# A change to a kernel

A Trainium2 kernel in raw Bass. Each change is traced through the code before it is run; then its result is given, and at the end why.

## The inputs

From the reference program:

~~~python
D_MODEL = 1024
BATCH = 1
SEQ = 128
DEPTH = 2
DEC_BATCH = 1
DEC_SEQ = 1024
PAST_LEN = 256
GRID_W = 64
HG_HEADS = 4
HG_DK = 64
HG_DV = 64
HG_QK = HG_HEADS * HG_DK
HG_W = HG_HEADS * HG_DV
DA_HEADS = 4
DA_DQK = 64
DA_DV = 2 * DA_DQK
DA_QK = 2 * DA_HEADS * DA_DQK
DA_W = DA_HEADS * DA_DV
HY_W = D_MODEL - HG_W - DA_W
HY_ORDER = 2
HY_SHORT = 3
HY_POS_EMB = 33
HY_HIDDEN = 64
HY_SHORT_DECAY_PCT = 0.3
HY_LONG_DECAY_PCT = 1.5
HY_TARGET = 1e-2
N_EXPERTS = 16
EC_CAPACITY_FACTOR = 2
D_FF_EXPERT = 1024
N_MOD = 6
CHUNK = 32
Q_BLOCK = 128
ROPE_BASE = 10000.0
NORM_EPS = 1e-6
IN_SIZES = (HG_QK, HG_QK, HG_QK, HG_W, HG_W, DA_QK, DA_QK, DA_W, (HY_ORDER + 1) * HY_W)
D_IN = 3 * HG_QK + 2 * HG_W + 2 * DA_QK + DA_W + (HY_ORDER + 1) * HY_W
kernel_name = 'hybrid_diffusion_step'
F32 = jnp.float32
~~~

The reference program's inputs, by name, type and shape:

~~~text
x_prompt: float32 [1, 128, 1024]
x_sample: float32 [1, 1024, 1024]
c: float32 [1, 1024]
cache_diff_k: float32 [1, 2, 4, 2, 256, 64]
cache_diff_v: float32 [1, 2, 4, 256, 128]
state_hgrn: float32 [1, 2, 2, 4, 64, 64]
c_ctx: float32 [1024]
norm_g: float32 [2, 2, 1024]
final_norm_g: float32 [1024]
w_mod: float32 [2, 1024, 6144]
b_mod: float32 [2, 6144]
w_in: float32 [2, 1024, 3584]
w_out: float32 [2, 1024, 1024]
hgrn_lb_logits: float32 [2, 2, 256]
hgrn_norm_g: float32 [2, 64]
diff_lambda: float32 [2, 4, 64]
diff_subln_g: float32 [2, 128]
hy_conv_w: float32 [2, 3, 768]
hy_conv_b: float32 [2, 768]
hy_filt_w1: float32 [2, 33, 64]
hy_filt_b1: float32 [2, 64]
hy_filt_w2: float32 [2, 64, 64]
hy_filt_b2: float32 [2, 64]
hy_filt_w3: float32 [2, 64, 1024]
hy_filt_freq: float32 [2, 2, 64]
hy_skip: float32 [2, 2, 256]
w_router: float32 [2, 1024, 16]
w_gate: float32 [2, 16, 1024, 1024]
w_up: float32 [2, 16, 1024, 1024]
w_down: float32 [2, 16, 1024, 1024]
~~~

## The kernel

This version passes the check below. Parts that the changes do not touch are left out, as marked.

~~~python
import math
from contextlib import ExitStack, contextmanager
import numpy as np
import concourse.bass as bass
from concourse import mybir
F32 = mybir.dt.float32
U32 = mybir.dt.uint32
I32 = mybir.dt.int32
ALU = mybir.AluOpType
ACT = mybir.ActivationFunctionType
AX = mybir.AxisListType
P = 128
# ... lines 13 to 15 left out
TOK = LAT + CTX
NT = TOK // P
# ... lines 18 to 23 left out
DQ = 64
# ... lines 25 to 28 left out
E = 16
# ... lines 30 to 34 left out
LEVELS = [64, 32, 16, 8, 4, 2, 1]
# ... lines 36 to 51 left out
        if i + 1 == len(numbers) or numbers[i + 1] != n + 1:
            nc.sync.sem_clear(range(numbers[first], n + 1))
            first = i + 1
@contextmanager
def stage(nc, m, *names):
    with ExitStack() as ctx:
        sems = {n: ctx.enter_context(nc.semaphore(f"{n}_{m.turn % 2}")) for n in names if n[:3] != "sw_"}
        sems.update({n: m.sw_sems[n] for n in names if n[:3] == "sw_"})
        soft = [n for n in names if n[:3] == "sw_"]
        clear(nc, m.used)
        m.held.close()
        with nc.Block(no_gpsimd_drain=not soft) as block:
            yield block, sems
        if soft:
            nc.gpsimd.dma_reset()
            nc.all_engine_barrier()
        m.used = [s.num for s in sems.values()]
        m.turn += 1
        m.held = ctx.pop_all()
W_ORDER = [1, 2, 0, 3, 11, 12, 13, 9, 10, 4, 5, 6, 7, 8]
TOK_BLOCKS = (3, 4, 9, 10)
def projection_pieces():
    out = []
    for slot, b in enumerate(W_ORDER):
        if b in TOK_BLOCKS:
            out += [(slot, b, 0, t) for t in range(NT)]
        else:
            out += [(slot, b, jj, q) for jj in range(2) for q in range(TOK // TC)]
    return out
PIECES = projection_pieces()
def end_of(b, jj=1):
    return max(p for p, x in enumerate(PIECES) if x[1] == b and x[2] <= jj) + 1
def w_in_block(m, l, slot):
    return m.d["w_in"][l].rearrange("(k p) (b n) -> b p k n", p=P, n=256)[W_ORDER[slot]]
def project_and_recur(nc, m, l):
    lb = m.lb
    NL = len(LEVELS) + 2
    HG_NAMES = ("loaded", "dve_small", "act_small", "softplus_x", "logsig", "keys_made", "diff", "softplus_d", "act_step",
                "gate_step", "scanned", "state_loaded", "rest", "from_a", "from_rest", "queries", "keys", "transposed",
                "keys_taken", "decay", "update", "chained", "s_stored", "s_cleared", "mask_loaded", "att_cleared",
                "span", "cleared", "weight", "operand", "plain", "scores", "placed", "out_done", "out_taken", "g_loaded",
                "step", "root", "out_ready", "hg_turned", "hg_kept")
    PR_NAMES = ("w_loaded0", "w_loaded1", "done", "taken", "hy_stored0", "hy_stored1", "av_stored0", "av_stored1",
                "av_stored2", "av_stored3")
    AT_NAMES = ("tables_loaded", "keys_loaded", "values_loaded", "lambda_loaded", "shuffled", "turned", "kept",
                "k_turned", "k_taken", "kv_stored", "lam_step", "lam_exp", "roped")
    T1 = [m.qe[:, i] for i in range(4)]
    T2 = [m.ke_t.rearrange("p c i n -> p (c i n)")[:, i * TOK:(i + 1) * TOK] for i in range(4)]
    T3 = [m.A.rearrange("p i c n -> p (i c n)")[:, i * TOK:(i + 1) * TOK] for i in range(4)]
    f = [m.fk[:, i] for i in range(4)]
    steps = [[(0, n), (1, LT - 1 - n)] for n in range(LT - 1)] + [[(0, LT), (1, LT)]]
    seq = []
    for ct in range(2):
        seq += [(ct, d, lev) for d in range(2) for lev in range(len(LEVELS))]
        seq += [(ct, 1, lev) for lev in range(len(LEVELS), NL)]
    ops = [sum(lev < len(LEVELS) for _, _, lev in seq[:n + 1]) for n in range(len(seq))]
    NS = len(seq)
    FIRST_HY = end_of(3)
    AT_LEVELS = FIRST_HY + 10
    with_piece = [n for n in range(NS) if n % 4 != 3 or n in (15, 31)]
    assert len(with_piece) == end_of(10) - AT_LEVELS
    def A(i, off):
        return m.A[:, i, :, off:off + P]
    def end(i):
        return m.A[:, i, :, P:P + 1].to_broadcast([P, NT, P])
    def tiles(x):
        return x.rearrange("p (c t) -> p c t", t=P)
# ... lines 119 to 126 stand in the diff
    with stage(nc, m, *HG_NAMES, *PR_NAMES, *AT_NAMES) as (block, s):
        @block.sync
        def _(sp):
            sp.dma_start(lb[:, 0:8], m.d["lb_logits"]).then_inc(s["loaded"], 16)
            sp.dma_start(m.lay[:, :], m.d["layer_const"][l].partition_broadcast(P)).then_inc(s["loaded"], 16)
            sp.dma_start(m.lamv[:, :], m.d["diff_lambda"][l].partition_broadcast(P)).then_inc(s["lambda_loaded"], 16)
            sp.dma_start(m.mask[:, :, :, :], m.d["hg_mask"]).then_inc(s["mask_loaded"], 16)
            sp.dma_start(m.hg_gain[:, :], m.d["hgrn_norm_g"][l].partition_broadcast(P)).then_inc(s["g_loaded"], 16)
            sp.wait_ge(s["s_cleared"], 1)
            for d in range(2):
                for ct in range(2):
                    for hh in range(2):
                        r, cols = slice(hh * DQ, (hh + 1) * DQ), slice(hh * DQ, (hh + 1) * DQ)
                        sp.dma_start(m.S[d][r, ct, 0 if d == 0 else LT - 1, cols], m.d["state"][l, d, ct, r, :])\
                            .then_inc(s["state_loaded"], 16)
            def load_w(slot):
                if slot < len(W_ORDER):
                    sp.wait_ge(s["done"], end_of(W_ORDER[slot - 2]))
                    sp.dma_start(m.Wr[:, slot % 2], w_in_block(m, l, slot)).then_inc(s[f"w_loaded{slot % 2}"], 16)
            for slot, b in enumerate(W_ORDER):
                if b >= 11:
                    for jj in range(2):
                        i = (b - 11) * 2 + jj
                        sp.wait_ge(s["taken"], end_of(b, jj))
                        sp.dma_start(m.zhy_dram[i * P:(i + 1) * P, :], m.zstage[:, i % 2])\
                            .then_inc(s[f"hy_stored{i % 2}"], 16)
                if b in (9, 10):
                    for t in range(NT):
                        n = (b - 9) * NT + t
                        sp.wait_ge(s["taken"], end_of(b) - NT + t + 1)
                        sp.dma_start(m.av_dram[t * P:(t + 1) * P, (b - 9) * 256:(b - 8) * 256], m.tstage[:, n % 4])\
                            .then_inc(s[f"av_stored{n % 4}"], 16)
                if b == 10:
                    sp.wait_ge(s["chained"], 8 * len(steps))
                    for d in range(2):
                        for ct in range(2):
                            for hh in range(2):
                                r = slice(hh * DQ, (hh + 1) * DQ)
                                sp.dma_start(m.o["s"][l, d, 2 * ct + hh], m.S[d][r, ct, LT, r])\
                                    .then_inc(s["s_stored"], 16)
                load_w(slot + 2)
                if b == 4:
                    sp.wait_ge(s["out_taken"], 6)
                    sp.dma_start(m.cos[:, :], m.d["rope_cos"]).then_inc(s["tables_loaded"], 16)
                    sp.dma_start(m.sin[:, :], m.d["rope_sin"]).then_inc(s["tables_loaded"], 16)
                    for j in range(2):
                        for h in range(HEADS):
                            sp.dma_start(m.kraw[:, j, h, :].rearrange("p (m d) -> p m d", d=DQ),
                                         m.d["cache_k"][l, h, :, j * P:(j + 1) * P, :].rearrange("m t d -> t m d"))\
                                .then_inc(s["keys_loaded"], 16)
                    for j in range(2):
                        sp.dma_start(m.vctx[:, j], m.d["cache_v"][l, :, j * P:(j + 1) * P, :].rearrange("h t v -> t h v"))\
                            .then_inc(s["values_loaded"], 16)
                    for n in range(4):
                        sp.wait_ge(s[f"av_stored{n}"], 16 * ((2 * NT - n + 3) // 4))
                    sp.dma_start(m.av[:, :, :], m.av_dram.rearrange("(t p) v -> p t v", p=P))\
                        .then_inc(s["values_loaded"], 16)
                    sp.wait_ge(s["values_loaded"], 48)
                    sp.dma_start(m.o["v"][l].rearrange("h t v -> t h v"),
                                 m.av[:, LT, :].rearrange("p (h v) -> p h v", v=DV)).then_inc(s["kv_stored"], 16)
            for i in range(2):
                sp.wait_ge(s[f"hy_stored{i}"], 48)
            sp.wait_ge(s["s_stored"], 128)
            sp.wait_ge(s["k_taken"], 3)
            for h in range(HEADS):
                sp.dma_start(m.o["k"][l, h].rearrange("m t d -> t m d"),
                             m.kout[:, h].rearrange("p (m d) -> p m d", d=DQ)).then_inc(s["kv_stored"], 16)
            sp.wait_ge(s["kv_stored"], 16 * (HEADS + 1))
        @block.gpsimd
        def _(pool):
# ... lines 197 to 203 stand in the diff
            for ct in range(2):
                nc.gpsimd.memset(m.att[:, ct], 0.0).then_inc(s["att_cleared"], 1)
            pool.wait_ge(s["tables_loaded"], 32)
            for i in range(8):
                pool.wait_ge(s["shuffled"], i + 1)
                x = m.aqk[:, i, 0:LAT]
                nc.gpsimd.tensor_tensor(x, x, m.cos[:, :], ALU.mult).then_inc(s["kept"], 1)
        @block.tensor
        def _(pe):
            order = iter(range(len(PIECES)))
            def piece():
                p = next(order)
                slot, b, jj, q = PIECES[p]
                if slot >= 2:
                    pe.wait_ge(s[f"w_loaded{slot % 2}"], 16 * (slot // 2))
                if p >= 2:
                    pe.wait_ge(s["taken"], p - 1)
                at = (6 + p % 2) * 512
                for k in range(KD):
                    if b in TOK_BLOCKS:
                        last = nc.tensor.matmul(m.ps[:, at:at + 256], m.hT[:, k, q * P:(q + 1) * P],
                                                m.Wr[:, slot % 2, k, :], start=(k == 0), stop=(k == KD - 1))
                    else:
                        last = nc.tensor.matmul(m.ps[:, at:at + TC], m.Wr[:, slot % 2, k, jj * P:(jj + 1) * P],
                                                m.hT[:, k, q * TC:(q + 1) * TC], start=(k == 0), stop=(k == KD - 1))
                last.then_inc(s["done"], 1)
            def turn_keys(i):
                pe.wait_ge(s["keys"], i + 1)
                if i >= 2:
                    pe.wait_ge(s["keys_taken"], i - 1)
                src = (m.E if i < 2 else m.X)[:, i % 2]
                for ch in range(NT):
                    at = (i % 2) * 1536 + ch * P
                    last = nc.tensor.transpose(m.ps[:, at:at + P], src[:, ch * P:(ch + 1) * P], m.ident[:, :])
                last.then_inc(s["transposed"], 1)
            def state_updates():
                pe.wait_ge(s["keys_taken"], 4)
                for n, pair in enumerate(steps):
                    for d, ch in pair:
                        for ct in range(2):
                            i = 2 * d + ct
                            at = (n * 4 + i) * DQ
                            for hh in range(2):
                                h = 2 * ct + hh
                                last = nc.tensor.matmul(m.ps[hh * DQ:(hh + 1) * DQ, at:at + DQ],
                                                        m.ke_t[:, ch, i, hh * DQ:(hh + 1) * DQ],
                                                        m.hi[:, ch, h * DQ:(h + 1) * DQ], start=True, stop=True)
                    last.then_inc(s["update"], 1)
            def level_scores(n):
                ct, d, lev = seq[n]
                if n == 0:
                    pe.wait_ge(s["chained"], 8 * len(steps))
                if n >= 2:
                    pe.wait_ge(s["placed"], n - 1)
                if n == NL + len(LEVELS):
                    pe.wait_ge(s["out_taken"], 3)
                if lev < len(LEVELS):
                    pe.wait_ge(s["operand"], ops[n])
                else:
# ... lines 263 to 273 stand in the diff
                for ch in range(NT):
                    at = ch * P
                    if ch < LT:
                        for dd in range(2):
                            nc.tensor.matmul(m.ps[:, at:at + P], m.qe[:, 2 * dd + ct, ch * P:(ch + 1) * P],
                                             m.S[dd][:, ct, ch, :], start=(dd == 0), stop=False)
                    for hh in range(2):
                        h = 2 * ct + hh
                        last = nc.tensor.matmul(m.ps[:, at + hh * DQ:at + (hh + 1) * DQ], m.att[:, ct, hh, ch, :],
                                                m.hi[:, ch, h * DQ:(h + 1) * DQ], start=(ch == LT),
                                                stop=(hh == 1 or ch == LT))
                    if ch % 4 == 3 or ch == NT - 1:
                        last.then_inc(s["out_done"], 1)
            for _ in range(FIRST_HY + 2):
                piece()
            for i in range(4):
                turn_keys(i)
                piece()
            piece()
            state_updates()
            for _ in range(3):
                piece()
            for n in range(NS):
                level_scores(n)
                if n in with_piece:
                    piece()
                if n in (NS // 2 - 1, NS - 1):
                    recurrent_out(n // (NS // 2))
            for _ in range(end_of(6) - end_of(10)):
                piece()
            pe.wait_ge(s["keys_loaded"], 16 * 8)
            pe.wait_ge(s["out_taken"], 6)
            for j in range(2):
                for h in range(HEADS):
                    last = nc.tensor.transpose(m.ps[:, j * 512 + h * P:j * 512 + (h + 1) * P], m.kraw[:, j, h, :],
                                               m.ident[:, :])
                last.then_inc(s["k_turned"], 1)
            for _ in range(len(PIECES) - end_of(6)):
                piece()
            pe.wait_ge(s["out_ready"], 1)
            for ct in range(2):
                if ct == 1:
                    pe.wait_ge(s["k_taken"], 2)
                for t in range(NT):
                    at = (1 - ct) * 1536 + t * P
                    last = nc.tensor.transpose(m.ps[:, at:at + P], m.o_sb[:, t, ct * P:(ct + 1) * P], m.ident[:, :])
                last.then_inc(s["hg_turned"], 1)
            pe.wait_ge(s["taken"], len(PIECES))
            for h in range(HEADS):
                last = nc.tensor.transpose(m.ps[:, 3072 + h * P:3072 + (h + 1) * P], m.aqk[:, 4 + h, LAT:TOK],
# ... lines 324 to 326 left out
        def _(act):
            c = Count(s["act_step"])
            order = iter(range(len(PIECES)))
            def evict():
# ... lines 331 to 333 left out
                at, cols = (6 + p % 2) * 512, slice(q * TC, (q + 1) * TC)
                func, scale = ACT.Copy, 1.0
                if b in (1, 2):
                    out = m.fk[:, (b - 1) * 2 + jj, cols]
                elif b == 0:
                    out = m.hq[:, jj, cols]
# ... lines 340 to 353 left out
                else:
                    if b == 5 and jj == 0 and q == 0:
                        act.wait_ge(s["s_stored"], 128)
                    out, scale = m.aqk[:, (b - 5) * 2 + jj, cols], DQ ** -0.5 if b < 7 else 1.0
# ... lines 358 to 395 left out
                    evict()
            for _ in range(5):
                evict()
            def take(i):
                act.wait_ge(s["transposed"], i + 1)
                nc.scalar.activation(m.ke_t[:, :, i, :],
                                     m.ps[:, (i % 2) * 1536:(i % 2) * 1536 + TOK].rearrange("p (c n) -> p c n", n=P),
                                     ACT.Copy).then_inc(s["keys_taken"], 1)
            for i in range(4):
                if i == 2:
                    evict()
                    evict()
                if i >= 2:
                    take(i - 2)
                    evict()
                    act.wait_ge(s["queries"], i - 1)
                act.wait_ge(s["scanned"], i + 1)
                nc.scalar.activation(tiles(m.X[:, i % 2, 0:TOK]), A(i, 1 if i < 2 else 0), ACT.Exp)\
                    .then_inc(s["from_a"], 1)
                if i < 2:
                    evict()
                act.wait_ge(s["rest"], i + 1)
                nc.scalar.activation(m.E[:, i % 2, 0:TOK], m.E[:, i % 2, 0:TOK], ACT.Exp)\
                    .then_inc(s["from_rest"], 1)
                if i < 2:
                    evict()
            nc.scalar.activation(m.dec[:, :, :], m.A[:, :, :, P], ACT.Exp).then_inc(s["decay"], 1)
            take(2)
            evict()
            take(3)
            def weight(n):
                if n >= NS:
                    return
                ct, d, lev = seq[n]
                if lev < len(LEVELS):
                    act.wait_ge(s["span"], ops[n])
                    nc.scalar.activation(m.E[:, n % 2, 0:TOK], m.E[:, n % 2, 0:TOK], ACT.Exp)\
# ... lines 433 to 445 stand in the diff
                    act.wait_ge(s["out_done"], 3 * ct + g + 1)
                    at = c0 * P
                    nc.scalar.activation(m.o_sb[:, c0:c0 + nch, ct * P:(ct + 1) * P],
                                         m.ps[:, at:at + nch * P].rearrange("p (c n) -> p c n", n=P), ACT.Copy)\
                        .then_inc(s["out_taken"], 1)
            weight(0)
            weight(1)
            for _ in range(AT_LEVELS - FIRST_HY - 5):
                evict()
            for n in range(NS):
                weight(n + 2)
                if n in with_piece:
                    evict()
                if n in (NS // 2 - 1, NS - 1):
                    take_out(n // (NS // 2))
            for _ in range(NT):
                evict()
            act.wait_ge(s["step"], 3)
            nc.scalar.activation(m.small[:, 0:n_rows], m.small[:, 0:n_rows], ACT.Sqrt).then_inc(s["root"], 1)
            for _ in range(end_of(6) - end_of(4)):
                evict()
            for j in range(2):
                act.wait_ge(s["k_turned"], j + 1)
                nc.scalar.activation(m.kctx[:, :, j * P:(j + 1) * P],
                                     m.ps[:, j * 512:(j + 1) * 512].rearrange("p (h n) -> p h n", n=P), ACT.Copy)\
                    .then_inc(s["k_taken"], 1)
            for _ in range(len(PIECES) - end_of(6)):
                evict()
            for ct in range(2):
                act.wait_ge(s["hg_turned"], ct + 1)
                at = (1 - ct) * 1536
                nc.scalar.activation(m.oT[:, ct], m.ps[:, at:at + TOK], ACT.Copy)
            act.wait_ge(s["k_turned"], 3)
            nc.scalar.activation(m.kout[:, :, :], m.ps[:, 3072:3584].rearrange("p (h n) -> p h n", n=P), ACT.Copy)\
                .then_inc(s["k_taken"], 1)
        @block.vector
        def _(dve):
# ... lines 483 to 522 left out
            for i in range(4):
                dve.wait_ge(s["gate_step"], 4 + i + 1)
                for ch in range(NT):
                    last = nc.vector.tensor_tensor_scan(m.A[:, i, ch, 1:], m.ones[:, :], m.A[:, i, ch, 1:], 0.0,
                                                        ALU.mult, ALU.add)
                last.then_inc(s["scanned"], 1)
            for i in range(4):
                if i >= 2:
                    dve.wait_ge(s["transposed"], i - 1)
                    dve.wait_ge(s["queries"], i - 1)
# ... lines 533 to 535 left out
                wq, wk = (m.X, m.E) if i < 2 else (m.E, m.X)
                dve.wait_ge(s["from_a"], i + 1)
                dve.wait_ge(s["from_rest"], i + 1)
                nc.vector.tensor_tensor(m.qe[:, i], m.hq[:, i % 2], wq[:, i % 2, 0:TOK], ALU.mult)\
                    .then_inc(s["queries"], 1)
                nc.vector.tensor_tensor(wk[:, i % 2, 0:TOK], f[i], wk[:, i % 2, 0:TOK], ALU.mult)\
                    .then_inc(s["keys"], 1)
            def span(n):
                if n >= NS:
                    return
                ct, d, lev = seq[n]
                if lev >= len(LEVELS):
                    return
                i, h, b = 2 * d + ct, LEVELS[lev], n % 2
                if n >= 2:
                    dve.wait_ge(s["operand"], ops[n - 2])
                a = m.A[:, i]
                nb = P // (2 * h)
                lo, hi = halves(m.E[:, b, 0:TOK], h)
                mid = a[:, :, 0:P].rearrange("p c (b w) -> p c b w", w=2 * h)[:, :, :, h:h + 1]\
                    .to_broadcast([P, NT, nb, h])
                shift = 1 if d == 0 else 0
                w = a[:, :, shift:shift + P].rearrange("p c (b two j) -> p c b two j", two=2, j=h)
                left, right = w[:, :, :, 0, :], w[:, :, :, 1, :]
                nc.vector.tensor_tensor(lo, mid, left, ALU.subtract)
                nc.vector.tensor_tensor(hi, right, mid, ALU.subtract).then_inc(s["span"], 1)
            def operands(n):
                if n >= NS:
                    return
                ct, d, lev = seq[n]
                if lev >= len(LEVELS):
                    return
                i, h, b = 2 * d + ct, LEVELS[lev], n % 2
                if n >= 2:
                    dve.wait_ge(s["scores"], n - 1)
                lo, hi = halves(m.E[:, b, 0:TOK], h)
                dve.wait_ge(s["weight"], ops[n])
                xlo, xhi = halves(m.X[:, b, 0:TOK], h)
                qlo, qhi = halves(m.hq[:, ct], h)
# ... lines 575 to 584 stand in the diff
                if (d, lev) == (0, 0):
                    dve.wait_ge(s["att_cleared"], ct + 1)
                else:
# ... lines 588 to 594 stand in the diff
                msk = msk.unsqueeze(1).unsqueeze(1).to_broadcast([P, 2, NT, 64 // h, h])
                nc.vector.copy_predicated(out, msk, dat).then_inc(s["placed"], 1)
            dve.wait_ge(s["queries"], 4)
            span(0)
            span(1)
            dve.wait_ge(s["state_loaded"], 128)
            dve.wait_ge(s["decay"], 1)
            dve.wait_ge(s["update"], len(steps))
            for n, pair in enumerate(steps):
                for d, ch in pair:
                    for ct in range(2):
                        i = 2 * d + ct
                        if n and ch != LT:
                            dve.wait_ge(s["chained"], 8 * (n - 1) + 2 * i + 2)
                        for hh in range(2):
                            r = slice(hh * DQ, (hh + 1) * DQ)
                            u = m.ps[r, (n * 4 + i) * DQ:(n * 4 + i + 1) * DQ]
                            if ch == LT:
                                nc.vector.tensor_copy(m.S[d][r, ct, ch, r], u).then_inc(s["chained"], 1)
                            else:
                                nxt = ch + 1 if d == 0 else ch - 1
                                nc.vector.scalar_tensor_tensor(m.S[d][r, ct, nxt, r], m.S[d][r, ct, ch, r],
                                                               m.dec[r, i, ch:ch + 1], u, ALU.mult, ALU.add)\
                                    .then_inc(s["chained"], 1)
            dve.wait_ge(s["mask_loaded"], 16)
            dve.wait_ge(s["cleared"], 1)
            operands(0)
            for n in range(NS):
                span(n + 2)
                operands(n + 1)
                place(n)
            c = Count(s["step"])
            dve.wait_ge(s["out_taken"], 6)
            c.then_wait(dve, nc.vector.tensor_tensor(m.hsq[:, :, :], m.o_sb[:, :, :], m.o_sb[:, :, :], ALU.mult))
            c.then_wait(dve, nc.vector.tensor_reduce(sm, m.hsq.rearrange("p c (h v) -> p c h v", v=DQ), AX.X, ALU.add))
            c.then_wait(dve, nc.vector.tensor_scalar(m.small[:, 0:n_rows], m.small[:, 0:n_rows], 1.0 / DQ, EPS, ALU.mult,
                                                     ALU.add))
            dve.wait_ge(s["root"], 1)
            c.then_wait(dve, nc.vector.reciprocal(m.small[:, 0:n_rows], m.small[:, 0:n_rows]))
            c.then_wait(dve, nc.vector.tensor_tensor(o4, o4, sm.unsqueeze(3).to_broadcast([P, NT, HEADS, DQ]),
                                                     ALU.mult))
            dve.wait_ge(s["g_loaded"], 16)
            c.then_wait(dve, nc.vector.tensor_tensor(o4, o4, m.hg_gain[:, :].unsqueeze(1).unsqueeze(1)
                                                     .to_broadcast([P, NT, HEADS, DQ]), ALU.mult))
# ... lines 639 to 652 left out
def conv_weights(m, j, both=False):
# ... lines 654 to 658 left out
def attention(nc, m, l):
# ... lines 660 to 678 left out
    with stage(nc, m, "spectra_loaded", "z_loaded0", "z_loaded1", "z_loaded2", "centred", "tapped", "scores0", "scores1", "scores2", "step", "peak", "probs0", "probs1", "probs2", "ratio", "combined",
# ... lines 680 to 691 left out
        def _(pe):
            def score(n, g):
                if n >= (n_late if g else NJ):
                    return
                qt, h = jobs[n]
                if n:
                    pe.wait_ge(s[f"probs{g}"], 2 * n)
                keys = group_keys(qt, h, g)
                for mp in range(2):
                    r = slice(mp * DQ, (mp + 1) * DQ)
                    last = nc.tensor.matmul(banks[g][:, mp, 0:keys.shape[1]], m.aqk[r, h, qt * P:(qt + 1) * P],
                                            keys[r], start=True, stop=True)
                last.then_inc(s[f"scores{g}"], 1)
# ... lines 705 to 736 left out
            for g in range(3):
                score(0, g)
            for n in range(NJ + 1):
                score(n + 1, 0)
                score(n + 1, 1)
                turn(n - 1, 1)
                score(n + 1, 2)
# ... lines 744 to 748 left out
        def _(dve):
            c = Count(s["ratio"])
            st = Count(s["step"])
            def maxima(n):
# ... lines 753 to 759 left out
                for g in range(3):
                    if g:
                        dve.wait_ge(s[f"scores{g}"], n + 1)
# ... lines 763 to 809 left out
        def _(act):
# ... lines 811 to 822 left out
            def take(n, r):
# ... lines 824 to 829 left out
                nc.scalar.activation(m.aT[:, n % 2, js[0]:js[-1] + 1, :].rearrange("p a b -> p (a b)"),
                                     m.ps[:, 3072:3072 + len(js) * P], ACT.Copy).then_inc(s["taken"], 1)
# ... lines 832 to 865 left out
    return sum(engine in TAKERS[PAIRS[i][0]] for i in range(q + 1))
def modulate_filter_norm(nc, m, l):
# ... lines 868 to 875 left out
    with stage(nc, m, *(f"w_loaded{b}" for b in range(NBUF)), "w_used", "rows_kept", "turned", "mod_kept", "mod_shaped", "step",
# ... lines 877 to 938 left out
        def _(pe):
# ... lines 940 to 959 left out
            def hidden(layer):
                for c0, c1 in ((0, 512), (512, HT)):
                    for half in range(2):
                        r = slice(half * HID, (half + 1) * HID)
# ... lines 964 to 969 left out
            def taps(p):
                for dd in range(2):
# ... lines 972 to 974 left out
                    if len(TAP_PAIRS[p]) == 1:
                        for half, c0 in ((0, HT - HID), (1, 0)):
                            r = slice(half * HID, (half + 1) * HID)
                            last = nc.tensor.matmul(m.ps[r, dd * 1024:dd * 1024 + 512], m.hy_h[r, c0:c0 + HID], w[r],
                                                    start=True, stop=True)
                    else:
                        for half, t in enumerate(TAP_PAIRS[p]):
                            r, c0 = slice(half * HID, (half + 1) * HID), t * P - half * HT
# ... lines 983 to 1058 left out
        def _(act):
            def keep(b):
# ... lines 1061 to 1065 left out
                nc.scalar.activation(m.mod_rows[:, b % 2, :], m.ps[:, 3072:3584], ACT.Copy)\
# ... lines 1067 to 1112 left out
            for q, (kind, part, ft) in enumerate(PAIRS):
                base = (q % 2) * 1024
                if kind == "late":
# ... lines 1116 to 1118 left out
                    nc.scalar.activation(m.parts[part][ft][0], m.ps[:, base:base + 1024].rearrange("p (h x) -> p h x", h=2),
                                         ACT.Copy).then_inc(s["taken_act"], 1)
                elif kind == "early":
                    act.wait_ge(s["spectrum"], q + 1)
                    nc.scalar.activation(m.parts[part][ft][1][:, 1], m.ps[:, base + 512:base + 1024], ACT.Copy)\
                        .then_inc(s["taken_act"], 1)
                elif kind == "ctx":
                    act.wait_ge(s["spectrum"], q + 1)
                    nc.scalar.activation(m.f_ctx.rearrange("p n c -> p (n c)"), m.ps[:, base:base + 1024], ACT.Copy)\
# ... lines 1128 to 1138 left out
        def _(dve):
# ... lines 1140 to 1171 left out
            for p, pair in enumerate(TAP_PAIRS):
                a0, step, n = pair[0], pair[-1] - pair[0] or 1, len(pair)
                for dd in range(2):
                    dve.wait_ge(s["taps_done"], 2 * p + dd + 1)
                    tiles = slice(a0, pair[-1] + 1, step)
# ... lines 1177 to 1245 left out
            def take_rows(q):
# ... lines 1247 to 1249 left out
                for i in range(2):
                    at = slice(32 * i, 32 * i + 2)
# ... lines 1252 to 1288 left out
def mix_and_norm(nc, m, l):
# ... lines 1290 to 1300 left out
    with stage(nc, m, *(f"unit{p}" for p in range(4)), *(f"inv{p}" for p in range(4)), *(f"z{j}" for j in range(3, 6)),
# ... lines 1302 to 1511 left out
        def _(act):
# ... lines 1513 to 1518 left out
            def take_in(ct):
                act.wait_ge(s["turned_in"], ct + 1)
                at = 4 * ct * 512
                nc.scalar.activation(m.hu[:, 0:LT, ct * P:(ct + 1) * P],
                                     m.ps[:, at:at + LAT].rearrange("p (t n) -> p t n", n=P), ACT.Copy)\
                    .then_inc(s["hu_ready"], 1)
                nc.scalar.activation(m.hu[:, LT, ct * P:(ct + 1) * P], m.ps[:, at + LAT:at + TOK], ACT.Copy)\
                    .then_inc(s["hu_ctx"], 1)
            def take(ct):
                act.wait_ge(s["turned"], ct + 1)
                at = 4 * ct * 512
                nc.scalar.activation(m.hu[:, 0:LT, ct * P:(ct + 1) * P],
                                     m.ps[:, at:at + LAT].rearrange("p (t n) -> p t n", n=P), ACT.Copy)\
                    .then_inc(s["hu_ready"], 1)
            def copy_late(n):
# ... lines 1534 to 1536 left out
                nc.scalar.activation(m.late_copy[:, n % 2], late_phases(n % 2), ACT.Copy).then_inc(s["copied"], 1)
# ... lines 1538 to 1542 left out
            def scale_rows(a, b):
                for i in range(a, b):
                    t, h = ROWS[i]
                    row = m.o_att[:, t, h * DV:(h + 1) * DV]
                    last = nc.scalar.activation(row, row, ACT.Copy, scale=m.small[:, i:i + 1])
# ... lines 1548 to 1568 left out
            nc.scalar.activation(m.hu[:, LT, :], m.ps[:, 7 * 512 + 256:8 * 512], ACT.Copy).then_inc(s["hu_ctx"], 1)
            copy_late(3)
            for g, (h, t0, t1) in enumerate(groups):
                act.wait_ge(s["att_turned"], g + 1)
                at = (g % 2) * 512
                nc.scalar.activation(m.oT[:, 2 + h, t0 * P:t1 * P], m.ps[:, at:at + (t1 - t0) * P], ACT.Copy,
# ... lines 1575 to 1583 left out
            def keep(q):
                act.wait_ge(s["routed"], q + 1)
                nc.scalar.activation(m.by_expert[:, q * TC:(q + 1) * TC], m.ps[:, 3072:3072 + TC], ACT.Copy)\
# ... lines 1587 to 1603 left out
            nc.scalar.activation(m.aff.rearrange("p t e -> p (t e)"), m.ps[:, 3584:3584 + NT * E], ACT.Copy)
# ... lines 1605 to 1607 left out
        def _(dve):
# ... lines 1609 to 1655 left out
            def multiply(order, ct):
                cols = slice(order * HYW + ct * P, order * HYW + (ct + 1) * P)
# ... lines 1658 to 1665 left out
            def merge(order, ct):
                n = 2 * order + ct
                pairs = m.fold_c.rearrange("p (r q two x) -> p r q two x", r=2, q=2, two=2)
# ... lines 1669 to 1689 left out
            def ctx_products(order):
                cols = slice(order * HYW, (order + 1) * HYW)
# ... lines 1692 to 1777 left out
def route_and_experts(nc, m, l):
# ... lines 1779 to 1782 left out
    with stage(nc, m, "centred", "exps", "aff", "turned", "aff_t", "found", "cast", "rev_loaded", "sel_turned", "sel_kept",
# ... lines 1784 to 1933 left out
        def _(act):
# ... lines 1935 to 1937 left out
            nc.scalar.activation(m.aff_t[0:E2, 0:LAT // 2], m.ps[0:E2, 512:1024], ACT.Copy).then_inc(s["aff_t"], 1)
            nc.scalar.activation(m.aff_t[0:E, LAT // 2:LAT // 2 + P], m.ps[0:E, 1024:1024 + P], ACT.Copy)\
                .then_inc(s["aff_t"], 1)
            act.wait_ge(s["sel_turned"], 1)
            nc.scalar.activation(m.sel.rearrange("p n e -> p (n e)"), m.ps[:, 2048:2048 + 2 * E2], ACT.Copy)\
                .then_inc(s["sel_kept"], 1)
            for e in range(E):
# ... lines 1945 to 1954 left out
                for n in range(8):
                    act.wait_ge(s["down_done"], e * 8 + n + 1)
                    at = (4 + n % 2) * 512
                    for a, b, g in ((0, CAP_L, 0), (CAP_L, CAP, 1)):
                        last = nc.scalar.activation(m.yT[:, n, a:b], m.ps[:, at + a:at + b], ACT.Copy,
# ... lines 1960 to 1962 left out
            nc.scalar.activation(m.p_y[:, 1], m.ps[:, D:2 * D], ACT.Copy).then_inc(s["p_rows"], 1)
        @block.vector
        def _(dve):
# ... lines 1966 to 1976 left out
            for cols, out in ((slice(0, half), m.affp[:, 0:half, 0:E]), (slice(half, LT), m.affp[:, 0:half, 32:E2]),
                              (slice(LT, NT), m.affp[:, half:half + 1, 0:E])):
# ... lines 1979 to 2055 left out
def epilogue(nc, m):
    with stage(nc, m, *(f"x_loaded{t}" for t in range(NT)), "g_loaded", "squared", "mean", "root", "inverse", "gained",
# ... lines 2058 to 2061 left out
        def _(sp):
            for t in range(NT):
                sp.dma_start(m.er_x[:, t], m.x_dram[t * P:(t + 1) * P, :]).then_inc(s[f"x_loaded{t}"], 16)
            sp.dma_start(gain, m.d["final_norm_g"].partition_broadcast(P)).then_inc(s["g_loaded"], 16)
# ... lines 2066 to 2080 left out
        def _(dve):
            for a in range(NT // G):
                r = slice(a * G, (a + 1) * G)
# ... lines 2084 to 2089 left out
                if a == 0:
                    dve.wait_ge(s["g_loaded"], 16)
# ... lines 2092 to 2100 left out
def build(nc, d, outs):
# ... lines 2102 to 2104 left out
    m.used, m.held, m.turn = [], ExitStack(), 0
    with ExitStack() as ctx:
        def sb(name, shape, dt=F32):
            return ctx.enter_context(nc.sbuf_tensor(name, shape, dt))
        m.ps = ctx.enter_context(nc.psum_tensor("ps", [P, 8 * 512], F32))
        m.ident = sb("ident", [P, P])
        m.ones = sb("ones", [P, P])
        m.cond = sb("cond", [P, KD, 2])
        m.select = sb("select_sb", [P, 2])
        m.mod = sb("mod", [P, NMOD * KD, 2])
        rows = sb("row_stats", [P, 4, NT])
        m.ss, m.ms, m.rt, m.rs = (rows[:, i] for i in range(4))
        m.small = sb("small", [P, NT * HEADS])
        m.dec = sb("dec", [P, 4, NT])
        m.lb = sb("lb", [P, 36])
        m.lam = sb("lam", [P, 4])
        m.lay = sb("lay", [P, 4])
        m.hg_gain = sb("hg_gain", [P, DQ])
        arena = sb("arena", [P, ARENA])
        def view(at, *dims):
            n = int(np.prod(dims))
            assert at + n <= ARENA, (at, dims)
            a = arena[:, at:at + n]
            names = "abcd"[:len(dims)]
            if len(dims) == 1:
                return a
            return a.rearrange(f"p ({' '.join(names)}) -> p {' '.join(names)}", **dict(zip(names, dims)))
        m.view = view
        m.R_OT, m.R_ZC, m.R_ZT, m.R_W, m.R_FREE = 0, 9216, 25344, 34560, 42752
        m.hT = m.oT = view(m.R_OT, KD, TOK)
        m.Wr = view(9216, 2, KD, 256)
        m.fk, m.hq = view(13312, 4, TOK), view(17920, 2, TOK)
        m.hi = m.o_sb = view(20224, NT, 256)
        m.xbuf = view(9216, NT, D)
        m.xbuf0, m.sq0 = view(24832, NT, D), view(24832 + NT * D, D)
        m.A = view(22528, 4, NT, P + 1)
        m.qe = view(27172, 4, TOK)
# ... lines 2142 to 2148 stand in the diff
        m.zstage = view(49060, 2, TOK)
        m.tstage = view(51364, 4, 256)
        m.lamv = view(51364, 4 * DQ)
        m.hsq, m.gate = view(22528, NT, 256), view(24832, NT, 256)
        m.aqk = view(31780, 2 * HEADS, TOK)
        m.av = view(43300, NT, HEADS * DV)
        m.cos, m.sin = view(13312, LAT), view(14336, LAT)
        m.rot = view(15360, 2, LAT)
        m.kout = view(17408, HEADS, P)
        m.kraw = view(18176, 2, HEADS, P)
        m.kctx = view(40996, HEADS, PAST)
        m.vctx = view(42020, 2, HEADS, DV)
        m.prob = view(17408, 2, 2, LAT + PAST)
        m.aT = view(22528, 2, (LAT + PAST) // P, P)
        m.nmax, m.rsum, m.total = view(43044, 40, 2), view(43124, 40, 2), view(43204, 40, 2)
        m.sums, m.mix, m.part = view(52004, 40, 2, 3), view(52244, 40), view(52284, 2, 2, 3)
        m.o_att = view(9216, NT, 512)
        m.z = [view(at, TOK) for at in (13824, 14976, 16128, 6912, 8064, 6912)]
        m.iunit = [view(at, 2, 2, LAT // 4) for at in (13824, 14848, 15872, 18944)]
        m.hv = [view(at + TOK * n, TOK) for at, js in ((29184, 2), (19968, 4)) for n in range(js)]
        m.ctab = view(24576, 4, CTX)
        m.c_y = view(35584, 2, HYW)
        m.h_r, m.h_i = view(25088, LT, 512), view(47908, LT, 512)
        m.late_copy = view(16896, 2, LAT)
        m.hys = arena[:, 31488:35584].rearrange("p (t r n f c) -> p t r n f c", t=2, r=2, n=4, f=2)
        m.hu = view(36352, NT, HYW)
        m.funit = [view(38656 + 1024 * p, 2, 2, LAT // 4) for p in range(4)]
        m.fold_b, m.fold_c = view(42752, 2 * LAT), view(44800, 2 * LAT)
        m.c_f = view(46848, 2, 512)
        m.select_e = sb("select_e_sb", [P, E])
        m.row_number = sb("row_number_sb", [P, 1])
        m.sub_gain = sb("sub_gain", [P, 1])
        conv = sb("layer_weights", [P, 84 + LAYER_SMALL - 28])
        m.layer_small = conv[:, 84 - 28:]
        m.hy_cw, m.hy_cb, m.hy_skip = conv[:, 56:74], conv[:, 74:80], conv[:, 80:84]
        m.b_mod, m.norm_g = conv[:, 84:84 + NMOD * KD], conv[:, 84 + NMOD * KD:]
        m.hy_sum, m.hy_rn, m.hy_cb2, m.hy_skip2 = (conv[:, 8 * i:8 * i + 8].rearrange("p (g n) -> p g n", g=2)
# ... lines 2186 to 2274 left out
def host_arrays(i):
# ... lines 2276 to 2290 left out
    a["state"] = i["state_hgrn"][0].reshape(2, 2, 2, P, DQ)
    a["hgrn_norm_g"] = i["hgrn_norm_g"]
    mask = np.zeros((P, 2, len(LEVELS) + 2, 64), np.uint32)
    key = np.arange(P)[:, None]
    col = np.arange(64)
    for n, h in enumerate(LEVELS):
# ... lines 2297 to 2299 left out
    for par in range(2):
        mask[:, :, len(LEVELS) + par] = (key == 2 * col + par)[:, None]
    a["hg_mask"] = mask
    pos = np.arange(LAT)
    sub = np.arange(P) % DQ
# ... lines 2305 to 2311 left out
    a["diff_lambda"] = i["diff_lambda"].reshape(DEPTH, 4 * DQ)
# ... lines 2313 to 2315 left out
    for half in range(2):
        r = slice(half * HID, (half + 1) * HID)
# ... lines 2318 to 2358 left out
OUTS = {"x": (TOK, D), "k": (DEPTH, HEADS, 2, CTX, DQ), "v": (DEPTH, HEADS, CTX, DV),
        "s": (DEPTH, 2, HEADS, DQ, DQ)}
# ... lines 2361 to 2372 left out
~~~

## The check

Each version is built for the chip and then run in the instruction-level simulator with its race detector on. The run must end, and the outputs must be finite and agree with the reference within bounds. A version can fail by a data race, a semaphore race, a deadlock, NaN or inf, wrong values, a read of memory that it has not written, or a refusal by the build. The simulator fills memory that was never written with NaN and refuses most reads of bytes that still belong to an earlier tile. The race detector takes semaphore waits and drains, with what follows from them, as order. Queue order serves between TensorE's matmuls and transposes, except in the row-tile case below; on another engine it does not order a compute instruction's write after an earlier compute instruction's read, whatever the distance. It also counts as data races, when nothing orders them, two engines on one PSUM bank and 32-partition quadrant, reads included; two matmuls from different row tiles of one tiling mode into one bank and quadrant; and two Pool instructions in which different Q7 cores both read or both write the same 16 partitions, the cores being counted from each operand's start partition. A wait on an engine's compute instruction covers its earlier compute instructions. Most reads of SBUF or PSUM bytes last written under another tensor's name are refused, padding included.

## Change 1, to the kernel above

~~~diff
--- before.py
+++ after.py
@@ -119,8 +119,8 @@
     def halves(x, h):
         v = x.rearrange("p (c b two j) -> p c b two j", c=NT, two=2, j=h)
         return v[:, :, :, 0, :], v[:, :, :, 1, :]
-    def queries(b, hh, h):
-        return m.xq[hh * DQ:(hh + 1) * DQ, b, :, hh].rearrange("p c (b j) -> p c b j", j=h)
+    def queries(b, h):
+        return m.xq[:, b].rearrange("p c (b j) -> p c b j", j=h)
     n_rows = NT * HEADS
     o4 = m.o_sb.rearrange("p c (h v) -> p c h v", v=DQ)
     sm = m.small[:, 0:n_rows].rearrange("p (c h) -> p c h", h=HEADS)
@@ -197,7 +197,6 @@
             for d in range(2):
                 last = nc.gpsimd.memset(m.S[d][:, :, :, :], 0.0)
             last.then_inc(s["s_cleared"], 1)
-            nc.gpsimd.memset(m.xq[:, :, :, :, :], 0.0)
             pool.wait_ge(s["transposed"], 4)
             nc.gpsimd.memset(m.X[:, :, :], 0.0).then_inc(s["cleared"], 1)
             pool.wait_ge(s["update"], len(steps))
@@ -263,11 +262,11 @@
                     pe.wait_ge(s["plain"], n + 1 - ops[n])
                 operands = [m.X[:, n % 2]] if lev < len(LEVELS) else [m.fk[:, ct], m.fk[:, 2 + ct]]
                 for ch in range(NT):
-                    at = (n % 2) * 1536 + ch * P
                     for keys in operands:
-                        last = nc.tensor.matmul(m.ps[:, at:at + P], keys[:, ch * P:(ch + 1) * P],
-                                                m.xq[:, n % 2, ch].rearrange("p hh t -> p (hh t)"),
-                                                start=keys is operands[0], stop=keys is operands[-1])
+                        for hh in range(2):
+                            r, at = slice(hh * DQ, (hh + 1) * DQ), (n % 2) * 1536 + (hh * NT + ch) * 64
+                            last = nc.tensor.matmul(m.ps[:, at:at + 64], keys[r, ch * P:(ch + 1) * P], m.xq[r, n % 2, ch],
+                                                    start=keys is operands[0], stop=keys is operands[-1])
                 last.then_inc(s["scores"], 1)
             def recurrent_out(ct):
                 pe.wait_ge(s["placed"], (ct + 1) * (NS // 2))
@@ -433,13 +432,10 @@
                         .then_inc(s["weight"], 1)
                 else:
                     act.wait_ge(s["scores"], n - 1)
-                    for hh in range(2):
-                        r = slice(hh * DQ, (hh + 1) * DQ)
-                        last = nc.scalar.activation(
-                            m.xq[r, n % 2, :, hh],
-                            m.hq[r, ct].rearrange("p (c j two) -> p c j two", c=NT, two=2)[:, :, :, lev - len(LEVELS)],
-                            ACT.Copy)
-                    last.then_inc(s["plain"], 1)
+                    nc.scalar.activation(
+                        m.xq[:, n % 2],
+                        m.hq[:, ct].rearrange("p (c j two) -> p c j two", c=NT, two=2)[:, :, :, lev - len(LEVELS)],
+                        ACT.Copy).then_inc(s["plain"], 1)
             def take_out(ct):
                 for g, c0 in enumerate(range(0, NT, 4)):
                     nch = min(4, NT - c0)
@@ -575,10 +571,7 @@
                 klo, khi = halves(f[i], h)
                 keys, wk, k0, wq, q0 = (xlo, lo, klo, hi, qhi) if d == 0 else (xhi, hi, khi, lo, qlo)
                 nc.vector.tensor_tensor(keys, wk, k0, ALU.mult)
-                for hh in range(2):
-                    r = slice(hh * DQ, (hh + 1) * DQ)
-                    last = nc.vector.tensor_tensor(queries(b, hh, h), wq[r], q0[r], ALU.mult)
-                last.then_inc(s["operand"], 1)
+                nc.vector.tensor_tensor(queries(b, h), wq, q0, ALU.mult).then_inc(s["operand"], 1)
             def place(n):
                 ct, d, lev = seq[n]
                 dve.wait_ge(s["scores"], n + 1)
@@ -588,7 +581,7 @@
                     dve.wait_ge(s["placed"], n)
                 h = LEVELS[lev] if lev < len(LEVELS) else 1
                 dat = m.ps[:, (n % 2) * 1536:(n % 2) * 1536 + TOK]\
-                    .rearrange("p (c hh b j) -> p hh c b j", c=NT, hh=2, j=h)
+                    .rearrange("p (hh c b j) -> p hh c b j", c=NT, hh=2, j=h)
                 msk = m.mask[:, d, lev].rearrange("p (b j) -> p b j", j=h)
                 half = (1 if d == 0 else 0) if lev < len(LEVELS) else lev - len(LEVELS)
                 out = m.att[:, ct].rearrange("p hh c (b two j) -> p hh c b two j", two=2, j=h)[:, :, :, :, half, :]
@@ -2142,7 +2135,7 @@
         m.S = [view(31780, 2, NT, P), view(34084, 2, NT, P)]
         m.X = view(36388, 2, TOK)
         m.E = view(38692, 2, TOK)
-        m.xq = view(40996, 2, NT, 2, 64)
+        m.xq = view(40996, 2, NT, 64)
         m.ke_t = view(43300, NT, 4, P)
         m.att = view(43300, 2, 2, NT, P)
         m.mask = view(47908, 2, 9, 64).bitcast(U32)
~~~

### Trace

1. The diff, hunk by hunk.
- `queries(b, h)` views `m.xq[:, b]` on all 128 partitions, without the `hh` axis.
- The Pool `memset` of `m.xq` is removed; it carried no increment.
- `level_scores`: one 128-row, 128-column matmul per (ch, keys) becomes two 64-row, 64-column matmuls, on partitions 0-63 and 64-127, at `at = (n % 2) * 1536 + (hh * NT + ch) * 64`. Semaphore `scores`.
- `weight` (ACT): one Copy into `m.xq[:, n % 2]` replaces two; semaphore `plain`.
- `operands` (DVE): one `tensor_tensor` replaces two; semaphore `operand`.
- `place`: PSUM is read as `(hh c b j)` instead of `(c hh b j)`.
- `m.xq` shrinks to `view(40996, 2, NT, 64)`.

2. Constants. The state outputs and `steps` use `LT` as the last chunk, with 1024 latent and 128 context tokens: TOK = 1152, NT = 9, LT = 8. The arena agrees: `m.E` at 38692 minus `m.X` at 36388 is 2304 = 2 × 1152. `seq` has 2 × (14 + 2) = 32 entries; n = 14, 15, 30, 31 are the plain levels with two key operands.

3. Space of `m.xq`. Old size 2 × 9 × 128 = 2304, ending at 43300 where `m.ke_t` begins. New size 1152, ending at 42148. The view lies inside the old one, so no new overlap arises.

4. The removed memset. Is any byte of `m.xq` now read before it is written? The memset supplied the zero off-diagonal blocks. In the new layout `operands(n)` writes `queries(b, h)`, shape [128, 9, 64/h, h], that is all 576 elements on all partitions of slot b, before PE passes `pe.wait_ge(s["operand"], ops[n])`. For plain levels ACT writes the whole slot before `plain`. Every byte read is written first. The memset had no wait and no increment; `cleared` still comes from the `m.X` memset, and the DVE wait on it remains. The neighbours on Pool, the `m.S` memsets and the `m.X` memset, stay separated by `pool.wait_ge(s["transposed"], 4)`. The tail 42148-43300 is later used by `m.vctx`, which a DMA writes before use.

5. Operand legality. DVE: `wq` and `q0` come from `halves`, shape [128, 9, 64/h, h], matching the output; both SBUF inputs start at partition 0. The line above, `tensor_tensor(keys, wk, k0, ALU.mult)`, has the same shapes. ACT: input [128, 9, 64] with step 2, output [128, 9, 64]. Counts of `operand` and `plain` are unchanged, one per level. PE: `keys[r, ...]` is [64, 128] and `m.xq[r, n % 2, ch]` is [64, 64], both starting at partition 0 or both at 64. The Trainium skill, "TensorE: Matmul & The Clock Gate", states that the row position of the tile follows the start partition of the operands, at 0/32/64/96. So hh = 0 and hh = 1 are two different row tiles of one 64-row mode, both writing PSUM partitions 0-127.

6. Values. Old: the sum over 128 rows with zero blocks gave, for head hh, the sum over its own 64 rows. New: the same sum directly, at column (hh × 9 + ch) × 64. `place` reads index ((hh × 9 + c) × 64 + b × h + j), which is the same column. The layout is consistent. Each 64-column output starts at a multiple of 64 and so stays within one 512-column bank.

7. Banks, for even n (base 0). hh = 0 writes columns ch × 64: ch 0-7 in bank 0 (0-511), ch 8 at 512-575 in bank 1. hh = 1 writes (9 + ch) × 64: ch 0 at 576-639, up to ch 6 at 960-1023, all bank 1; ch 7 at 1024 and ch 8 at 1088, bank 2. For odd n the base 1536 is bank 3, and the pattern repeats in banks 3, 4, 5.

Issue order for n = 0: (ch 0, hh 0) bank 0, (ch 0, hh 1) bank 1, ..., (ch 4, hh 0) bank 0, (ch 4, hh 1) column 832 bank 1, ..., (ch 6, hh 1) bank 1, (ch 7, hh 0) bank 0, (ch 7, hh 1) bank 2, (ch 8, hh 0) bank 1, (ch 8, hh 1) bank 2.

8. Do two row tiles write one bank and quadrant without order? Bank 1 is written by row tile 64 for ch 0-6 and then by row tile 0 for ch 8, on all four quadrants. All waits of `level_scores` (`chained`, `placed`, `out_taken`, `operand`, `plain`) stand before the `ch` loop, and `last.then_inc(s["scores"], 1)` comes after it. No wait or drain lies between (ch 6, hh 1) and (ch 8, hh 0); two matmuls into other banks separate them. The check grants queue order between TensorE instructions except across row tiles, and counts this pair as a data race. The Trainium skill, "PSUM — Partial Sum Buffer", states that different row tiles cannot use one bank at the same time, that software must synchronise them, and that disjoint columns in the same bank and quadrant still collide. The disjoint columns 512-575 and 576-1023 therefore do not close it. The pair exists at n = 0, on every schedule.

9. Across levels. Level n reuses the banks of level n - 2 after `pe.wait_ge(s["placed"], n - 1)`, and `place` waits on `scores`, so that reuse is ordered. `piece()` writes banks 6 and 7. `state_updates` precedes n = 0 through `chained`. The attention stage also uses row tiles, through `banks[g][:, mp, ...]`; the definition of `banks` is left out.

10. Accumulation at plain levels, n = 14. For one ch the order is (keys0, hh 0, start), (keys0, hh 1, start), (keys1, hh 0), (keys1, hh 1). A start clears the written-bits of its bank; this would break the sum only if both hh share a bank for the same ch. From step 7 the pairs are (0, 1) for ch 0-6, (0, 2) for ch 7, (1, 2) for ch 8: always different banks. Later starts clear bits of groups already complete, leaving data intact. The sums are right.

11. Reuse of `m.xq` slots. DVE writes slot b after `dve.wait_ge(s["scores"], n - 1)`, ACT after `act.wait_ge(s["scores"], n - 1)`; the increment sits on the last matmul of level n - 2, and a wait on an engine's compute instruction covers its earlier compute instructions. These writes are ordered after PE's reads.

12. Weighing. Shapes, values, accumulation flags, semaphore counts and first writes all close. One fault stands: in `level_scores(0)`, matmuls of row tile 64 (ch 0-6) and row tile 0 (ch 8) write PSUM bank 1 with nothing but queue order between them, repeated at every level. It is certain on every schedule, and nothing in the printed lines points to an earlier refusal by the build. The forecast is a data race of the PSUM bank kind.

Verdict before the run: it fails with a data race (chance of passing: 6 in 100).

### Result

The version failed with a data race.

~~~text
PsumBankConflict: PSUM bank conflict (core 0): PE WRITE(ps) and the earlier PE WRITE(ps) both use PSUM bank 1, partitions 0-31, and nothing orders them: the earlier instruction is PE instruction #706 and engine PE is only synchronized with PE instructions through #676. PSUM collision: two Tensor Engine matmuls from different row tiles (stationary operands at SBUF partitions 64 and 0, tiling mode 64x128) write the same PSUM bank quadrant (partitions 0-127 and 0-127) without ordering. The PE array runs different row tiles of one tiling mode concurrently; on trn2 this is NRT error 1004 (PSUM_COLLISION) at 4 or more fp32 columns per matmul and silently wrong sums at 1-2 columns.
Prior Instruction I-1665 :  PE Matmult out=[dt.float32@ps_set+960:[[4096, 128], [1, 64]]] in=[dt.float32@arena_set+3394980:[[52400, 64], [1, 64]], dt.float32@arena_set+3390756:[[52400, 64], [1, 128]]] start_tensor_calc=True stop_tensor_calc=True tile_size=(64, 128) tile_position=(64, 0) 
Current Instruction I-1668 :  PE Matmult out=[dt.float32@ps_set+512:[[4096, 128], [1, 64]]] in=[dt.float32@arena_set+41508:[[52400, 64], [1, 64]], dt.float32@arena_set+37412:[[52400, 64], [1, 128]]] start_tensor_calc=True stop_tensor_calc=True tile_size=(64, 128) tile_position=(0, 0) 
~~~

## Trying a fix

Step 8 of the trace found this. Columns 960 (row tile 64, ch 6) and 512 (row tile 0, ch 8) are the message's two writes in bank 1; PE is synchronized only through #676, before the earlier #706. Two heads of 576 columns cannot avoid sharing one of three banks, so the repair must supply a completion wait or an explicit drain between them.

~~~diff
--- before.py
+++ after.py
@@ -91,5 +91,5 @@
                 "keys_taken", "decay", "update", "chained", "s_stored", "s_cleared", "mask_loaded", "att_cleared",
                 "span", "cleared", "weight", "operand", "plain", "scores", "placed", "out_done", "out_taken", "g_loaded",
-                "step", "root", "out_ready", "hg_turned", "hg_kept")
+                "step", "root", "out_ready", "hg_turned", "hg_kept", "bank_free")
     PR_NAMES = ("w_loaded0", "w_loaded1", "done", "taken", "hy_stored0", "hy_stored1", "av_stored0", "av_stored1",
                 "av_stored2", "av_stored3")
@@ -263,4 +263,6 @@
                 operands = [m.X[:, n % 2]] if lev < len(LEVELS) else [m.fk[:, ct], m.fk[:, 2 + ct]]
                 for ch in range(NT):
+                    if ch == LT:
+                        pe.wait_ge(s["bank_free"], n + 1)
                     for keys in operands:
                         for hh in range(2):
@@ -268,4 +270,6 @@
                             last = nc.tensor.matmul(m.ps[:, at:at + 64], keys[r, ch * P:(ch + 1) * P], m.xq[r, n % 2, ch],
                                                     start=keys is operands[0], stop=keys is operands[-1])
+                    if ch == LT - 2:
+                        last.then_inc(s["bank_free"], 1)
                 last.then_inc(s["scores"], 1)
             def recurrent_out(ct):
~~~

Row tile 64 finishes its part of the shared bank at ch 6; row tile 0 enters it only at ch 8, now behind `bank_free`. One increment per level matches `n + 1`, and the next increment follows the wait in PE order. Odd levels repeat this in bank 4. The added semaphore needs room among the stage's names, and a value fault might have been hidden, but layout and accumulation order agree, so passing is likely. Chance of passing: 90 in 100.

The patched version passed the check.

The pass confirms that the wait on `bank_free` orders the two row tiles in the shared bank, and that layout, sums and counts agree with the reference; the patched version was not run on a chip. The patch cures the fault. It gives up the possible overlap of (ch 8, hh 0) with the matmuls up to (ch 6, hh 1), once per level, and keeps the split and the smaller `m.xq`. The printed lines show no other place to mend.

## Why change 1 failed

The rule stands in the message and in the Trainium skill, "PSUM — Partial Sum Buffer": different row tiles must not write one bank and quadrant at once, and software must order them. The kernel before the change used all 128 rows in each score matmul, so queue order sufficed.

On a chip. The hazard is real on trn2, where that page reports error 1004 from 4 fp32 columns upward; these outputs have 64. Whether this pair overlaps in time on a chip is not run.

The trace in hindsight. Steps 7 and 8 decided it: the bank of each output, counted per row tile, gave the pair before the run.

Step 4 is only partly true in "The tail 42148-43300 is later used by `m.vctx`": `m.vctx` spans 42020-43044, and `m.nmax`, `m.rsum` and `m.total` take 43044-43284.

Step 2 inferred NT = 9: `NT = TOK // P` is printed, but the lines that set `LAT` and `CTX` are left out. Column 960 = (9 + 6) × 64, for hh 1 and ch 6, agrees with it. Step 9 left `banks` open, being unprinted.

The patched version leaves the removed memset, the single DVE and ACT writes, the column formula and the matmul order as the change made them. Its pass therefore supports steps 4, 5, 6, 10 and 11 in this layout.

To carry over. When a matmul is split over rows into matmuls whose operands start at different partitions, here 0 and 64, compute the PSUM bank of every output per row tile, including the chunk that crosses a 512-column boundary. Matmuls of different row tiles of one tiling mode that write one bank and quadrant must be ordered by more than the queue, by a wait on the earlier one's completion or a drain, even where the columns are disjoint.
